# A change to a kernel

A Trainium2 kernel in raw Bass. Each change is traced through the code before it is run; then its result is given, and at the end why.

## The inputs

From the reference program:

~~~python
D_MODEL = 1024
BATCH = 1
SEQ = 512
DEPTH = 2
CHUNK = 64
NORM_EPS = 1e-6
L2_EPS = 1e-6
D_FF = 2816
MACARON_WEIGHT = 0.5
DN_HEADS = 4
DN_HEAD_DIM = 128
DN_WIDTH = DN_HEADS * DN_HEAD_DIM
CONV_K = 4
SWA_Q_HEADS = 8
SWA_KV_HEADS = 2
SWA_GROUP = SWA_Q_HEADS // SWA_KV_HEADS
SWA_HEAD_DIM = 64
SWA_Q_WIDTH = SWA_Q_HEADS * SWA_HEAD_DIM
SWA_KV_WIDTH = SWA_KV_HEADS * SWA_HEAD_DIM
SWA_WINDOW = 128
WINDOW_CHUNKS = SWA_WINDOW // CHUNK
ROPE_THETA = 10000.0
MIX_SPLIT_SIZES = (DN_WIDTH, DN_WIDTH, DN_WIDTH, DN_WIDTH, DN_HEADS, DN_HEADS,
                   SWA_Q_WIDTH, SWA_KV_WIDTH, SWA_KV_WIDTH, D_MODEL, D_MODEL)
MIX_IN_WIDTH = sum(MIX_SPLIT_SIZES)
kernel_name = "hybrid_gdn_swa_macaron_block"
_drawn_inputs = setup_inputs
def setup_inputs(seed: int = 0) -> dict:
    key = jax.random.key(seed)
    ks = jax.random.split(key, 24)
    f32 = jnp.float32
    def dense(k, fan_in, fan_out):
        return jax.random.normal(k, (DEPTH, fan_in, fan_out), f32) * fan_in ** -0.5
    def gain(k, n):
        return 1.0 + 0.02 * jax.random.normal(k, (DEPTH, n), f32)
    dt = jnp.exp(jax.random.uniform(ks[10], (DEPTH, DN_HEADS), f32, math.log(1e-3), math.log(1e-1)))
    return {
        "x": jax.random.normal(ks[0], (BATCH, SEQ, D_MODEL), f32),
        "ffn1_pre_norm": gain(ks[1], D_MODEL),
        "ffn1_w_in": dense(ks[2], D_MODEL, 2 * D_FF),
        "ffn1_w_out": dense(ks[3], D_FF, D_MODEL),
        "ffn1_post_norm": gain(ks[4], D_MODEL),
        "mix_pre_norm": gain(ks[5], D_MODEL),
        "mix_w_in": dense(ks[6], D_MODEL, MIX_IN_WIDTH),
        "dn_conv_w": jax.random.normal(ks[7], (DEPTH, CONV_K, 3 * DN_WIDTH), f32) * CONV_K ** -0.5,
        "dn_a_log": jnp.log(jax.random.uniform(ks[8], (DEPTH, DN_HEADS), f32, 1.0, 16.0)),
        "dn_dt_bias": dt + jnp.log(-jnp.expm1(-dt)),
        "dn_out_norm": gain(ks[9], DN_HEAD_DIM),
        "swa_sinks": jax.random.normal(ks[11], (DEPTH, SWA_Q_HEADS), f32),
        "w_branch_a": dense(ks[12], DN_WIDTH, D_MODEL),
        "w_branch_b": dense(ks[13], SWA_Q_WIDTH, D_MODEL),
        "mix_w_out": dense(ks[14], D_MODEL, D_MODEL),
        "mix_post_norm": gain(ks[15], D_MODEL),
        "ffn2_pre_norm": gain(ks[16], D_MODEL),
        "ffn2_w_in": dense(ks[17], D_MODEL, 2 * D_FF),
        "ffn2_w_out": dense(ks[18], D_FF, D_MODEL),
        "ffn2_post_norm": gain(ks[19], D_MODEL),
    }
def setup_inputs(seed=0):
    import zlib
    import numpy as np
    out = dict(_drawn_inputs(seed))
    spreads = {}
    factors = {'ffn1_post_norm': 2.955,
     'dn_out_norm': 8.839,
     'swa_sinks': 8.0,
     'ffn2_pre_norm': 4.145,
     'ffn2_post_norm': 16.281,
     'mix_post_norm': 3.0}
    for name, (base, spread) in spreads.items():
        noise = np.random.default_rng([zlib.crc32(name.encode()), seed]).standard_normal(out[name].shape)
        drawn = base * np.exp(spread * noise) if base else spread * noise
        out[name] = jnp.asarray(drawn.astype(out[name].dtype))
    for name, factor in factors.items():
        out[name] = (out[name] * factor).astype(out[name].dtype)
    return out
~~~

## The kernel

This version passes the check below. Parts that the changes do not touch are left out, as marked.

~~~python
import concourse.bass as bass
from concourse import mybir
from contextlib import ExitStack
DEPTH, SEQ, D, FF = 2, 512, 1024, 2816
P = 128
KT = D // P
FT = FF // P
TT = SEQ // P
CH = 64
NCH = SEQ // CH
H = 4
EPS = 1e-6
DK_SCALE = float(P) ** -0.5
SWA_SCALE = float(CH) ** -0.5
RING = 4
RAWS = 2
A_CHUNKS = (FT // 2) * (KT // 2)
B_CHUNKS = FT
M_CHUNKS = 56
LAST = 4
LAYER_CHUNKS = 2 * (A_CHUNKS + B_CHUNKS) + M_CHUNKS
CHUNK_A = (0, A_CHUNKS + B_CHUNKS + M_CHUNKS)
CHUNK_M = A_CHUNKS + B_CHUNKS
M_UNITS = 36 * 4 + 4 * 2 + 8 * 4 + 8
LAYER_UNITS = 2 * (4 * A_CHUNKS + B_CHUNKS) + M_UNITS
UNIT_A = (0, 4 * A_CHUNKS + B_CHUNKS + M_UNITS)
UNIT_M = 4 * A_CHUNKS + B_CHUNKS
FFN_TILES, M_TILES = 2 * FT, 16
LAYER_TILES = 2 * FFN_TILES + M_TILES
TILE_A = (0, FFN_TILES + M_TILES)
TILE_M = FFN_TILES
HALVES = range(16, 20)
def ends(L, n):
    return L == DEPTH - 1 and n == 2
def m_unit(j):
    return UNIT_M + (4 * j if j < 16 else 64 + 2 * (j - 16) if j < 20 else 72 + 4 * (j - 20) if j < 48 else 184 + (j - 48))
G_PRE = (0, 16, 8)
C_CONV = 24
C_ONORM = 72
C_ALOG, C_DT, C_SINK = 73, 77, 81
C_BA = 85
NPAR = C_BA + 64
K_ID, K_ONE, K_TRI, K_STRICT, K_ROT = (P * i for i in range(5))
# ... lines 44 to 46 left out
K_LEV = K_I8 + 8
LEVELS = (4, 5)
TOP = LEVELS[-1]
K_UP, K_BLK = K_LEV + 64 * len(LEVELS), K_LEV + 64 * len(LEVELS) + 64
NCONST = K_BLK + 64
SB = 16
# ... lines 53 to 103 left out
MIX_STEPS = mix_steps()
# ... lines 105 to 139 left out
def count_uses():
    seen, use = {b: 0 for b in (2, 3, 4, 5, 6, 7)}, {}
    for j in range(M_CHUNKS):
        for step in MIX_STEPS[j]:
            for b in banks_of(step):
                use[step, b] = seen[b]
                seen[b] += 1
    for h in range(1, 4):
        use[("lst", h), 5] = use[("lst", 0), 5]
    return use, seen
USE, USES = count_uses()
def block_cols(v, lev, odd):
    s = 1 << lev
    names = " ".join("pabcd"[:len(v.shape) - 1])
    w = v.rearrange(f"{names} (n o s) -> {names} n o s", o=2, s=s)
    return w[:, :, odd, :] if len(v.shape) == 2 else w[:, :, :, odd, :]
def half_cols(v, lev):
    return v.rearrange("p (c n s) -> p c n s", c=8, s=1 << lev)
class Signal:
    def __init__(self, handle, per, grant=0):
        self.h, self.per, self.grant = handle, per, grant
    def at(self, layer, n):
        return layer * self.per + (n + self.grant)
def trunk(nc, wstream, xin, par, gpost, consts, rope, out):
    f32, f32r = mybir.dt.float32, mybir.dt.float32r
    ALU, ACT, AX = mybir.AluOpType, mybir.ActivationFunctionType, mybir.AxisListType
    ctx = ExitStack()
    with ctx:
# ... lines 168 to 170 left out
        def at(name, shape, off, dt=f32):
            return nc.alloc_sbuf_tensor_at(name, shape, dt, offset=base + int(off))
        X_AT, HHI_AT, HLO_AT = 0, 16 * kb, 60 * kb
# ... lines 174 to 181 left out
        tmp = at("tmp", [P, 6, SEQ], 184 * kb)
# ... lines 183 to 185 left out
        def small(name, cols, dt=f32):
            off = free[0]
            free[0] += -(-cols // 8) * 32
            return at(name, [P, cols], off, dt)
# ... lines 190 to 193 left out
        ssx, msx, rx = small("ssx", 4), small("msx", 4), small("rx", 4)
        neghalf, half = small("neghalf", 4), small("half", 16)
# ... lines 196 to 211 left out
        Z = at("Z", [P, 16, CH], 48 * kb)
        S = at("S", [P, H, P], 48 * kb)
# ... lines 214 to 222 left out
        NN = at("NN", [P, 16, P], 60 * kb)
# ... lines 224 to 236 left out
        z = at("z", [P, H, SEQ], 144 * kb)
        gates = at("gates", [P, 16, SEQ], 72 * kb)
        yahi = at("yahi", [P, 4, SEQ], 24 * kb, f32r)
        yalo = at("yalo", [P, 4, SEQ], 32 * kb, f32r)
        ybhi = at("ybhi", [P, 4, SEQ], 8 * kb, f32r)
        yblo = at("yblo", [P, 4, SEQ], 40 * kb, f32r)
        m1 = [at("m1a", [P, 4, SEQ], 0), at("m1b", [P, 4, SEQ], 16 * kb)]
        ps = ctx.enter_context(nc.psum_tensor("ps", [P, 8 * SEQ], f32))
        def bank(b, lo=0, n=SEQ, p0=0, p1=P):
            return ps[p0:p1, b * SEQ + lo:b * SEQ + lo + n]
        x_home = nc.dram_tensor("x_home", [P, TT, D], f32).ap()
        dg_home = nc.dram_tensor("dg_home", [8, 16, SB, SB], f32).ap()
        sol_home = nc.dram_tensor("sol_home", [8, 16, SB, SB], f32).ap()
        def sem(name, per, grant=0):
            return Signal(ctx.enter_context(nc.semaphore(name)), per, grant)
        raw_ready = [sem(f"raw_ready{i}", LAYER_CHUNKS // RING * 16) for i in range(RING)]
        hi_done = sem("hi_done", LAYER_CHUNKS)
        split_done = sem("split_done", LAYER_CHUNKS, 4)
        gemm_done = sem("gemm_done", LAYER_UNITS, 16)
        tile_read = sem("tile_read", LAYER_TILES, 8)
        par_in, con_in = sem("par_in", 0), sem("con_in", 0)
        id_in, g_in = sem("id_in", 0), sem("g_in", 48)
        x_in = [sem(f"x_in{i}", 0) for i in range(TT)]
        prepared = sem("prepared", 0)
        y_done = sem("y_done", 9)
        ysq_done = sem("ysq_done", 12)
        msy_done = sem("msy_done", 12)
        ry_done = sem("ry_done", 12)
        yg_done = sem("yg_done", 24)
        x_new = sem("x_new", 24)
        xsq_done = sem("xsq_done", 12, 4)
        msx_done = sem("msx_done", 12, 4)
        rx_done = sem("rx_done", 12, 4)
        xs_done = sem("xs_done", 24, 8)
        turned = sem("turned", 24, 8)
        u_hi = sem("u_hi", 48, 16)
        u_lo = sem("u_lo", 48, 16)
        m_read = sem("m_read", 38)
        ff_tanh = sem("ff_tanh", 2 * FT)
        h_hi = sem("h_hi", 2 * FT)
        h_lo = sem("h_lo", 2 * FT)
        dve_link = sem("dve_link", DVE_LINKS)
        act_link = sem("act_link", ACT_LINKS)
        pool_link = sem("pool_link", POOL_LINKS)
        pe_begun, pool_begun = sem("pe_begun", 0), sem("pool_begun", 0)
        misc = {b: sem(f"misc{b}", USES[b]) for b in USES}
        misc_out = {b: sem(f"misc_out{b}", USES[b], 1) for b in USES}
        x_out = sem("x_out", 16)
        x_back = sem("x_back", 16)
# ... lines 286 to 341 left out
        def chunks(v):
            return v.rearrange("p (n c) -> p n c", c=CH)
        def attn_in(i):
            return sq[:, :, i, :] if i < 4 else chunks(sk[:, :])
        def many(v, n):
            return v.rearrange("p (a c) -> p a c", a=1).to_broadcast([P, n, 64])
        def pc(layer, col, n=1):
            return prm[:, bass.ds(layer * NPAR + col, n)]
        def tile_pair(t):
            return ps[:, t * D:(t + 1) * D]
        def slot_of(t, half):
            return tmp[:, 2 * (t % 2) + half, :]
        def turned_at(h, k, lo=0, n=2 * P):
            return bank(4 * h + 2 * (k // 4) + k % 2, (k % 4) // 2 * 2 * P + lo, n)
        def stage_gain(st, L, k):
            return pc(L, G_PRE[st] + k)
# ... lines 358 to 371 left out
            def load(L, c, s, cols=1024):
                s = (s + 3) % RING
                sp.wait_ge(split_done.h, split_done.at(L, c + 3 - RAWS + 1))
                sp.dma_start(raw[:, s % RAWS, 0:cols], wstream[L * LAYER_CHUNKS + (c + 3)][:, 0:cols]).then_inc(raw_ready[s].h, 16)
            def ffn(L, f):
                with sp.Fori(0, FT // 2) as it:
                    for s in range(4):
                        load(L, it * 4 + (CHUNK_A[f] + s), CHUNK_A[f] + s)
                for i in range(B_CHUNKS - 3 * ends(L, 2 * f)):
                    load(L, CHUNK_A[f] + A_CHUNKS + i, CHUNK_A[f] + A_CHUNKS + i)
# ... lines 382 to 407 left out
        def _(pe):
            pe.sem_inc(gemm_done.h, 16)
            def mm3(o, s, w, bhi, blo, first, last):
                lh, ll = whi[:, s, w * P:(w + 1) * P], wlo[:, s, w * P:(w + 1) * P]
                pe.matmul(o, lh, bhi, start=first, stop=False)
                pe.matmul(o, lh, blo, start=False, stop=False)
                return pe.matmul(o, ll, bhi, start=False, stop=last)
            def turn_tile(L, st, t):
                h, lo = t // 2, t % 2 * P
                for half in range(2):
                    pe.wait_ge(xs_done.h, xs_done.at(L, 8 * (st - 1) + 2 * t + half + 1))
                    if t % 2 == 0 and half == 0 and (L or st):
                        pe.wait_ge(yg_done.h, yg_done.at(L, 8 * (st - 1) + 4 * h + 4))
                    for q in range(4):
                        last = pe.transpose(turned_at(h, 4 * half + q, lo, P), slot_of(t, half)[:, q * P:(q + 1) * P], ident)
                    last.then_inc(turned.h, 1)
# ... lines 424 to 441 left out
            def out_stage(L, n, c, kn, shi, slo, before):
                def part(k, t):
                    s, tok = (c + k) % RING, slice(t * P, (t + 1) * P)
                    for half in range(2):
                        o, w = bank(2 * t + half), slice(half * SEQ, half * SEQ + SEQ)
                        if k == 0:
                            before(0, 2 * t + half)
                        pe.matmul(o, shi[:, k, tok], whi[:, s, w], start=k == 0, stop=False)
                        pe.matmul(o, shi[:, k, tok], wlo[:, s, w], start=False, stop=False)
                        last = pe.matmul(o, slo[:, k, tok], whi[:, s, w], start=False, stop=k == kn - 1)
                    return last
                for k in range(kn - LAST):
                    pe.wait_ge(split_done.h, split_done.at(L, c + k + 1))
                    before(k, None)
                    for t in (2, 3, 0, 1):
                        last = part(k, t)
                    last.then_inc(gemm_done.h, 1)
                end = range(kn - LAST, kn)
                for t in range(2):
                    for k in end:
                        if t == 0:
                            pe.wait_ge(split_done.h, split_done.at(L, c + k + 1))
                            before(k, None)
                        last = part(k, t)
                    last.then_inc(y_done.h, 1)
                part(end[0], 2)
                part(end[0], 3).then_inc(gemm_done.h, 1)
                for k in end[1:]:
                    last = part(k, 2)
                last.then_inc(y_done.h, 1)
                if not ends(L, n):
                    turn_tile(L, n + 1, 0)
                for k in end[1:]:
                    last = part(k, 3)
                    last.then_inc(gemm_done.h, 1)
                    if k == end[1] and not ends(L, n):
                        turn_tile(L, n + 1, 1)
            def chunk(L, c, s, outs, ks, bhi, blo, k0, kn, before=None):
                pe.wait_ge(split_done.h, split_done.at(L, c + 1))
                for m, o in enumerate(outs):
                    if before is not None:
                        before(m)
                    for i, k in enumerate(ks):
                        last = mm3(o, s, i * len(outs) + m, bhi[:, k, :], blo[:, k, :], k == k0, k == kn - 1)
                    last.then_inc(gemm_done.h, 1)
            def ffn(L, f):
                def group_in(it, odd):
                    for s in range(4):
                        def before(m, s=s):
                            if s == 0 and not (isinstance(it, int) and it == 1):
                                pe.wait_ge(tile_read.h, tile_read.at(L, it * 4 + (TILE_A[f] - 8 + m + 1)))
                        chunk(L, it * 4 + (CHUNK_A[f] + s), (CHUNK_A[f] + s) % RING, [bank(4 * odd + m) for m in range(4)],
                              (2 * s, 2 * s + 1), uhi, ulo, 0, KT, before)
                def before_out(k, b):
                    if b is None:
                        pe.wait_ge(h_lo.h, h_lo.at(L, f * FT + k + 1))
                    else:
                        pe.wait_ge(tile_read.h, tile_read.at(L, TILE_A[f] + (36 + b - 4 if b >= 4 else 40 + b) + 1))
                first_group(L, 2 * f, CHUNK_A[f])
                group_in(1, 1)
                group_in(2, 0)
                with pe.Fori(3, FT // 2 - 1, 2) as it:
                    group_in(it, 1)
                    group_in(it + 1, 0)
                out_stage(L, 2 * f, CHUNK_A[f] + A_CHUNKS, FT, hhi, hlo, before_out)
            def use(L, step, b):
                pe.wait_ge(misc_out[b].h, misc_out[b].at(L, USE[step, b]))
            def done(ins, b):
                ins.then_inc(misc[b].h, 1)
            def free_of_waits():
                pe.sem_inc(pe_begun.h, 1)
            def mixer(L):
                def got(step, b):
                    pe.wait_ge(misc_out[b].h, misc_out[b].at(L, USE[step, b] + 1))
                def half(v, a, i):
                    return v[CH * a:CH * a + CH, i, :]
                def do(step):
# ... lines 519 to 693 left out
                    elif k == "sv":
# ... lines 695 to 703 left out
                        for h in range(H):
                            last = pe.matmul(bank(4, h * P, P), Zf[:, 4 * t + h, :], vtm[:, t, h, :], start=True, stop=t == 0)
                            if t:
                                last = pe.matmul(bank(4, h * P, P), wneg[:, h, P * t:P * t + P], S[:, h, :], start=False, stop=True)
                        done(last, 4)
                    elif k == "so":
                        t = step[1]
                        if t:
                            use(L, step, 7)
                            free_of_waits()
                            for h in range(H):
                                last = pe.matmul(bank(7, h * P, P), kq[:, 1, h, P * t:P * t + P], S[:, h, :], start=True, stop=True)
                            done(last, 7)
                        use(L, step, 6)
# ... lines 718 to 720 left out
                        for h in range(H):
                            last = pe.matmul(bank(6, h * P, P), attnT[:, 4 * t + h, :], vn[:, h, :], start=True, stop=True)
                        done(last, 6)
                        if t < TT - 1:
                            use(L, step, 4)
                            for h in range(H):
                                last = pe.matmul(bank(4, h * P, P), ktl[:, t, h, :], vn[:, h, :], start=True, stop=True)
                            done(last, 4)
                    elif k == "otr":
# ... lines 730 to 742 left out
                        def before(m, i=i, g0=g0):
                            if i == 0:
                                prev = (g0 + m - 4 if g0 <= 16 else 14 + m if g0 == 18 and m > 1 else 16 + m if g0 == 18 else g0 + m - 4)
                                pe.wait_ge(m_read.h, m_read.at(L, prev + 1))
                                if g0 == 18 and m > 1:
                                    pe.wait_ge(misc_out[m].h, misc_out[m].at(L, USES[m]))
                        chunk(L, c, c % RING, [bank(m) for m in range(nt)], (2 * i, 2 * i + 1), uhi, ulo, 0, KT, before)
                    elif j >= 40:
                        grp, i = (j - 40) // 2, j % 2
                        y = (ybhi, yblo) if grp < 2 else (yahi, yalo)
                        def before(m, grp=grp, i=i):
                            if i == 0 and grp == 0:
                                pe.wait_ge(m_read.h, m_read.at(L, 34 + m + 1))
                            elif i == 0:
                                pe.wait_ge(tile_read.h, tile_read.at(L, TILE_M + 4 * grp + m - 4 + 1))
                            if m == 0 and grp % 2 == 0:
                                pe.wait_ge(ys_lo.h, ys_lo.at(L, 4 * (grp // 2) + 2 * i + 2))
                        chunk(L, c, c % RING, [bank(m) for m in range(4)], (2 * i, 2 * i + 1), *y, 0, 4, before)
                    for step in MIX_STEPS[j]:
                        do(step)
                def before_out(k, b):
                    if b is None:
                        pe.wait_ge(mg_lo.h, mg_lo.at(L, k + 1))
                    elif b >= 4:
                        pe.wait_ge(misc_out[b].h, misc_out[b].at(L, USES[b]))
                    else:
                        pe.wait_ge(tile_read.h, tile_read.at(L, TILE_M + 12 + b + 1))
                out_stage(L, 1, CHUNK_M + 48, KT, uhi, ulo, before_out)
            pe.wait_ge(id_in.h, 16)
            turn_tile(0, 0, 0)
            turn_tile(0, 0, 1)
            for L in range(DEPTH):
                ffn(L, 0)
                mixer(L)
                ffn(L, 1)
        @block.scalar
        def _(act):
            def split(s, slot_free, cols=1024):
                act.wait_ge(raw_ready[s].h, slot_free[0])
                act.wait_ge(gemm_done.h, slot_free[1])
                act.activation(whi[:, s, 0:cols], raw[:, s % RAWS, 0:cols], ACT.Copy).then_inc(hi_done.h, 1)
            def turn(L, c4):
                return L * (LAYER_CHUNKS // RING * 16) + c4
            linked = [0]
            def link(L, ins):
                linked[0] += 1
                ins.then_inc(act_link.h, 1)
                act.wait_ge(act_link.h, act_link.at(L, linked[0]))
            squares = [0]
            def y_square(L, n, t, unit):
                if t < 3:
                    act.wait_ge(y_done.h, y_done.at(L, 3 * n + t + 1))
                else:
                    act.wait_ge(gemm_done.h, gemm_done.at(L, unit + LAST))
                if t:
                    act.wait_ge(ysq_done.h, ysq_done.at(L, 4 * n + t))
                act.activation(junk[:, 0, :], tile_pair(t), ACT.Square, accum_out=ssy[:, t:t + 1]).then_inc(ysq_done.h, 1)
            def x_square(L, st, t):
                if L or st:
                    act.wait_ge(x_new.h, x_new.at(L, 8 * (st - 1) + 2 * t + 2))
                else:
                    act.wait_ge(x_in[t].h, 16)
                if t:
                    act.wait_ge(xsq_done.h, xsq_done.at(L, 4 * (st - 1) + t))
                act.activation(junk[:, 1, :], x[:, t, :], ACT.Square, accum_out=ssx[:, t:t + 1]).then_inc(xsq_done.h, 1)
            def x_scale(L, st, t):
                act.wait_ge(rx_done.h, rx_done.at(L, 4 * (st - 1) + t + 1))
                if t >= 2:
                    act.wait_ge(turned.h, turned.at(L, 8 * (st - 1) + 2 * (t - 2) + 2))
                for half in range(2):
                    act.activation(slot_of(t, half), x[:, t, half * SEQ:(half + 1) * SEQ], ACT.Copy, scale=rx[:, t:t + 1]) \
                       .then_inc(xs_done.h, 1)
            def u_round(L, st, h):
                for k in range(KT):
                    act.wait_ge(turned.h, turned.at(L, 8 * (st - 1) + 4 * h + 3 + k // 4))
                    if k >= 2:
                        act.wait_ge(u_lo.h, u_lo.at(L, 16 * (st - 1) + 8 * h + k - 1))
                    act.activation(uhi[:, k, 2 * P * h:2 * P * h + 2 * P], turned_at(h, k), ACT.Copy, scale=stage_gain(st, L, k)) \
                       .then_inc(u_hi.h, 1)
            def next_split(L, c, q, unit):
                split((c + q) % RING, (turn(L, 16 * ((c + q) // RING + 1)), gemm_done.at(L, unit + q + 1)))
            def boundary(L, n, c, unit):
                if ends(L, n):
                    for t in range(TT):
                        y_square(L, n, t, unit)
                    return
                L1, st = (L, n + 1) if n < 2 else (L + 1, 0)
                y_square(L, n, 0, unit)
                x_square(L1, st, 0)
                y_square(L, n, 1, unit)
                next_split(L, c, 0, unit)
                x_square(L1, st, 1)
                x_scale(L1, st, 0)
                y_square(L, n, 2, unit)
                x_scale(L1, st, 1)
                u_round(L1, st, 0)
                next_split(L, c, 1, unit)
                y_square(L, n, 3, unit)
                next_split(L, c, 2, unit)
                x_square(L1, st, 2)
                next_split(L, c, 3, unit)
                x_scale(L1, st, 2)
                x_square(L1, st, 3)
                x_scale(L1, st, 3)
                u_round(L1, st, 1)
            def group_out(L, f, it, odd):
                for i in range(2):
                    act.wait_ge(gemm_done.h, gemm_done.at(L, it * 16 + (UNIT_A[f] + 12 + 2 * i + 1)))
                    act.activation(tmp[:, 4 + i, :], bank(4 * odd + 2 * i), ACT.Tanh, scale=0.5).then_inc(ff_tanh.h, 1)
                for i in range(2):
                    act.wait_ge(tile_read.h, tile_read.at(L, it * 4 + (TILE_A[f] + 2 * i + 2)))
                    act.activation(hhi[:, bass.ds(it * 2 + i, 1), :].rearrange("p a s -> p (a s)") if not isinstance(it, int)
                                   else hhi[:, 2 * it + i, :], tmp[:, 2 + i, :], ACT.Copy, scale=0.5).then_inc(h_hi.h, 1)
            def ffn(L, f):
                def slot(it, s):
                    c = CHUNK_A[f] + s + 3
                    split(c % RING, (turn(L, it * 16 + 16 * (c // RING + 1)), gemm_done.at(L, it * 16 + (UNIT_A[f] + 4 * s))))
                def group(it, odd):
                    for s in range(4):
                        slot(it, s)
                    group_out(L, f, it, odd)
                for s in range(1, 4):
                    slot(0, s)
                group_out(L, f, 0, 0)
                group(1, 1)
                group(2, 0)
                with act.Fori(3, FT // 2 - 1, 2) as it:
                    group(it, 1)
                    group(it + 1, 0)
                ub = UNIT_A[f] + 4 * A_CHUNKS
                for i in range(B_CHUNKS - 3):
                    c = CHUNK_A[f] + A_CHUNKS + i + 3
                    split(c % RING, (turn(L, 16 * (c // RING + 1)), gemm_done.at(L, ub + i)))
                    if i == 10 and f == 0:
                        act.activation(bab[:, :].rearrange("p (k c) -> p k c", c=16)[:, :, 0:8], pc(L, C_BA, 64).rearrange("p (k c) -> p k c", c=8),
                                       ACT.Copy).then_inc(ba_hi.h, 1)
                boundary(L, 2 * f, CHUNK_A[f] + A_CHUNKS + B_CHUNKS, ub + B_CHUNKS - LAST)
            def mixer(L):
                def ready(step, b):
                    act.wait_ge(misc[b].h, misc[b].at(L, USE[step, b] + 1))
                def do(step):
# ... lines 884 to 902 left out
                    elif k == "conv":
# ... lines 904 to 906 left out
                        if i >= 2:
                            act.wait_ge(silu_done.h, silu_done.at(L, i - 1))
                        act.activation(tmp[:, 4 + i % 2, :], cv[:, h, 0:SEQ], ACT.Copy, scale=pc(L, C_CONV + 4 * i)).then_inc(tap0.h, 1)
                    elif k == "silu":
                        i = step[1]
                        act.wait_ge(conv_done.h, conv_done.at(L, i + 1))
                        act.activation(tmp[:, i % 2, :], tmp[:, 4 + i % 2, :], ACT.Tanh, scale=0.5).then_inc(c_tanh.h, 1)
                    elif k == "gprep":
                        act.activation(ealog[:, :], pc(L, C_ALOG, 4), ACT.Exp).then_inc(ea_done.h, 1)
# ... lines 916 to 947 left out
                    elif k == "lst":
# ... lines 949 to 952 left out
                        if h >= 2:
                            act.wait_ge(l_stat.h, l_stat.at(L, h - 1))
                        act.activation(tmp[:, 2 + h % 2, :], kq[:, 1, h, :], ACT.Square).then_inc(l_sq.h, 1)
                    elif k == "invp":
                        i, lev, b = step[1], step[2], banks_of(step)[0]
# ... lines 958 to 1017 left out
                    elif k == "so":
                        t = step[1]
                        if t:
                            ready(step, 7)
                            for h in range(H):
                                last = act.activation(tmp[:, 2, h * P:(h + 1) * P], bank(7, h * P, P), ACT.Copy,
                                                      scale=exs[:, 4 * t + h:4 * t + h + 1])
                            last.then_inc(misc_out[7].h, 1)
# ... lines 1026 to 1028 left out
                        for h in range(H):
                            last = act.activation(tmp[:, 3, h * P:(h + 1) * P], o[:, t, h, :], ACT.Square,
                                                  accum_out=sso[:, 4 * t + h:4 * t + h + 1])
                        last.then_inc(sso_done.h, 1)
                    elif k == "zsilu":
                        i = step[1]
                        act.wait_ge(m_read.h, m_read.at(L, 18 + i + 1))
                        if i >= 2:
                            act.wait_ge(z_done.h, z_done.at(L, i - 1))
                        act.activation(tmp[:, i % 2, :], z[:, i, :], ACT.Tanh, scale=0.5).then_inc(z_tanh.h, 1)
                    elif k == "ybs":
                        t = step[1]
# ... lines 1041 to 1045 left out
                        if h == 0:
                            act.wait_ge(misc_out[4].h, misc_out[4].at(L, USE[("otr", TT - 1), 4] + 1))
                        act.activation(yahi[:, h, :].rearrange("p (t c) -> p t c", c=P), o[:, :, h, :], ACT.Copy, scale=0.5).then_inc(ys_hi.h, 1)
                    elif k == "evac" and step[1] >= 46:
                        i = step[1] - 46
                        act.wait_ge(mg_done.h, mg_done.at(L, i + 1))
                        act.activation(uhi[:, i, :], tmp[:, 4 + i % 2, :], ACT.Copy, scale=0.5).then_inc(mg_hi.h, 1)
                for j in range(1, 48):
                    c = CHUNK_M + j + 3
                    split(c % RING, (turn(L, 16 * (c // RING + 1)), gemm_done.at(L, m_unit(j))), 512 if j + 3 in HALVES else 1024)
                    for step in MIX_STEPS[j]:
                        do(step)
                for j in range(48, M_CHUNKS - 3):
                    c = CHUNK_M + j + 3
                    split(c % RING, (turn(L, 16 * (c // RING + 1)), gemm_done.at(L, m_unit(j))))
                boundary(L, 1, CHUNK_M + M_CHUNKS, m_unit(M_CHUNKS - LAST))
            def first_split(q):
                act.wait_ge(raw_ready[q].h, 16)
                if q >= RAWS:
                    act.wait_ge(split_done.h, split_done.at(0, q - RAWS + 1))
                act.activation(whi[:, q, :], raw[:, q % RAWS, :], ACT.Copy).then_inc(hi_done.h, 1)
            act.wait_ge(par_in.h, 16)
            x_square(0, 0, 0)
            x_square(0, 0, 1)
            x_scale(0, 0, 0)
            first_split(0)
            x_scale(0, 0, 1)
            u_round(0, 0, 0)
            first_split(1)
            x_square(0, 0, 2)
            first_split(2)
            x_square(0, 0, 3)
            x_scale(0, 0, 2)
            first_split(3)
            x_scale(0, 0, 3)
            u_round(0, 0, 1)
            for L in range(DEPTH):
                linked[0] = 0
                ffn(L, 0)
                mixer(L)
                ffn(L, 1)
                assert linked[0] == ACT_LINKS, f"ACT_LINKS {linked[0]}"
        @block.vector
        def _(dve):
            dve.sem_inc(split_done.h, 4)
            dve.sem_inc(tile_read.h, 8)
            for b in USES:
                dve.sem_inc(misc_out[b].h, 1)
            linked = [0]
            def link(L, ins):
                linked[0] += 1
                ins.then_inc(dve_link.h, 1)
                dve.wait_ge(dve_link.h, dve_link.at(L, linked[0]))
            def split(L, c, s, cols=1024):
                dve.wait_ge(hi_done.h, hi_done.at(L, c + 1))
                dve.tensor_tensor(wlo[:, s, 0:cols], raw[:, s % RAWS, 0:cols], whi[:, s, 0:cols].bitcast(f32), ALU.subtract) \
                   .then_inc(split_done.h, 1)
            def y_mean(L, n, t):
                w = 1.0 if n == 1 else 4.0
                dve.wait_ge(ysq_done.h, ysq_done.at(L, 4 * n + t + 1))
                dve.tensor_scalar(msy[:, t:t + 1], ssy[:, t:t + 1], w / D, w * EPS, ALU.mult, ALU.add).then_inc(msy_done.h, 1)
            def y_gain(L, n, t):
                if t == 0:
                    dve.wait_ge(g_in.h, g_in.at(L, 16 * (n + 1)))
                if t >= 2 and not ends(L, n):
                    dve.wait_ge(turned.h, turned.at(L, 8 * n + 2 * (t - 2) + 2))
                for half in range(2):
                    if t >= 2 and ends(L, n):
                        dve.wait_ge(x_new.h, x_new.at(L, 8 * n + 2 * (t - 2) + half + 1))
                    dve.tensor_tensor(slot_of(t, half), bank(2 * t + half), gain[:, half * SEQ:(half + 1) * SEQ], ALU.mult).then_inc(yg_done.h, 1)
            def x_add(L, n, t):
                dve.wait_ge(ry_done.h, ry_done.at(L, 4 * n + t + 1))
                if n == 1 and t == 0:
                    dve.wait_ge(x_back.h, x_back.at(L, 16))
                for half in range(2):
                    dve.wait_ge(yg_done.h, yg_done.at(L, 8 * n + 2 * t + half + 1))
                    xt = x[:, t, half * SEQ:(half + 1) * SEQ]
                    dve.scalar_tensor_tensor(xt, slot_of(t, half), ry[:, t:t + 1], xt, ALU.mult, ALU.add).then_inc(x_new.h, 1)
            def x_mean(L, st, t):
                dve.wait_ge(xsq_done.h, xsq_done.at(L, 4 * (st - 1) + t + 1))
                dve.tensor_scalar(msx[:, t:t + 1], ssx[:, t:t + 1], 1.0 / D, EPS, ALU.mult, ALU.add).then_inc(msx_done.h, 1)
            def u_rest(L, st, h):
                for k in range(KT):
                    c = slice(2 * P * h, 2 * P * h + 2 * P)
                    dve.wait_ge(u_hi.h, u_hi.at(L, 16 * (st - 1) + 8 * h + k + 1))
                    dve.scalar_tensor_tensor(ulo[:, k, c], turned_at(h, k), stage_gain(st, L, k), uhi[:, k, c].bitcast(f32), ALU.mult,
                                             ALU.subtract).then_inc(u_lo.h, 1)
            def boundary(L, n, c):
                if ends(L, n):
                    for t in range(TT):
                        y_mean(L, n, t)
                        y_gain(L, n, t)
                        x_add(L, n, t)
                    return
                L1, st = (L, n + 1) if n < 2 else (L + 1, 0)
                y_mean(L, n, 0)
                y_gain(L, n, 0)
                x_add(L, n, 0)
                y_mean(L, n, 1)
                y_gain(L, n, 1)
                x_mean(L1, st, 0)
                x_add(L, n, 1)
                split(L, c, c % RING)
                x_mean(L1, st, 1)
                y_mean(L, n, 2)
                y_gain(L, n, 2)
                u_rest(L1, st, 0)
                split(L, c + 1, (c + 1) % RING)
                x_add(L, n, 2)
                y_mean(L, n, 3)
                split(L, c + 2, (c + 2) % RING)
                x_mean(L1, st, 2)
                y_gain(L, n, 3)
                x_add(L, n, 3)
                split(L, c + 3, (c + 3) % RING)
                x_mean(L1, st, 3)
                u_rest(L1, st, 1)
            def group_out(L, f, it, odd):
                for i in range(2):
                    dve.wait_ge(ff_tanh.h, ff_tanh.at(L, it * 2 + (f * FT + i + 1)))
                    dve.scalar_tensor_tensor(tmp[:, i, :], tmp[:, 4 + i, :], 1.0, bank(4 * odd + 2 * i), ALU.add, ALU.mult).then_inc(tile_read.h, 1)
                    dve.wait_ge(gemm_done.h, gemm_done.at(L, it * 16 + (UNIT_A[f] + 12 + 2 * i + 2)))
                    dve.wait_ge(tile_read.h, tile_read.at(L, it * 4 + (TILE_A[f] + 2 * i + 1)))
                    dve.tensor_tensor(tmp[:, 2 + i, :], tmp[:, i, :], bank(4 * odd + 2 * i + 1), ALU.mult).then_inc(tile_read.h, 1)
                for i in range(2):
                    dve.wait_ge(h_hi.h, h_hi.at(L, it * 2 + (f * FT + i + 1)))
# ... lines 1172 to 1176 left out
            def ffn(L, f):
                def group(it, odd):
                    for s in range(4):
                        split(L, it * 4 + (CHUNK_A[f] + s + 3), (CHUNK_A[f] + s + 3) % RING)
                    group_out(L, f, it, odd)
                for s in range(1, 4):
                    split(L, CHUNK_A[f] + s + 3, (CHUNK_A[f] + s + 3) % RING)
                group_out(L, f, 0, 0)
                group(1, 1)
                group(2, 0)
                with dve.Fori(3, FT // 2 - 1, 2) as it:
                    group(it, 1)
                    group(it + 1, 0)
                for i in range(B_CHUNKS - 3):
                    c = CHUNK_A[f] + A_CHUNKS + i + 3
                    split(L, c, c % RING)
                    if i == 10 and f == 0:
                        dve.wait_ge(ba_hi.h, ba_hi.at(L, 1))
                        both = bab[:, :].rearrange("p (k c) -> p k c", c=16)
                        dve.tensor_tensor(both[:, :, 8:16], pc(L, C_BA, 64).rearrange("p (k c) -> p k c", c=8), both[:, :, 0:8].bitcast(f32),
                                          ALU.subtract).then_inc(ba_lo.h, 1)
                boundary(L, 2 * f, CHUNK_A[f] + A_CHUNKS + B_CHUNKS)
            def mixer(L):
                def ready(step, b):
                    dve.wait_ge(misc[b].h, misc[b].at(L, USE[step, b] + 1))
                def got(step, b):
                    dve.wait_ge(misc_out[b].h, misc_out[b].at(L, USE[step, b] + 1))
                def cols(v, lo, n, w, p0=0, p1=P):
                    return v[p0:p1, lo:lo + n].rearrange("p (a c) -> p a c", c=1).to_broadcast([p1 - p0, n, w])
                def do(step):
                    k = step[0]
                    if k == "ba":
                        ready(step, 5)
                        dve.tensor_copy(tmp[0:16, 2, :], bank(5, 0, SEQ, 0, 16)).then_inc(misc_out[5].h, 1)
                    elif k == "bat":
                        ready(step, 5)
# ... lines 1213 to 1231 left out
                    elif k == "evac" and step[1] >= 38:
# ... lines 1233 to 1242 left out
                        else:
# ... lines 1244 to 1248 left out
                            dve.wait_ge(tile_read.h, tile_read.at(L, TILE_M + 8 + i + 1))
                            dve.tensor_tensor(tmp[:, 4 + i % 2, :], tmp[:, 4 + i % 2, :], m1[i // 4][:, i % 4, :], ALU.add).then_inc(mg_done.h, 1)
                            dve.wait_ge(mg_hi.h, mg_hi.at(L, i + 1))
                            dve.scalar_tensor_tensor(ulo[:, i, :], tmp[:, 4 + i % 2, :], 0.5, uhi[:, i, :].bitcast(f32), ALU.mult,
# ... lines 1253 to 1315 left out
                    elif k == "solve":
                        dve.wait_ge(tri_in.h, tri_in.at(L, 16))
                        dve.wait_ge(sol_init.h, sol_init.at(L, 1))
                        X = sol[:, 0:SB * SB].rearrange("p (i j) -> p i j", j=SB)
# ... lines 1320 to 1353 left out
                    elif k == "rope":
# ... lines 1355 to 1359 left out
                        if i < 4:
                            dve.tensor_tensor(attn_in(i), chunks(tmp[:, 2 + i % 2, :]), chunks(tmp[:, i % 2, :]), ALU.add).then_inc(roped.h, 1)
                        else:
                            dve.tensor_tensor(skz[0:CH, 0, :], tmp[0:CH, 2, :], tmp[0:CH, 0, :], ALU.add)
                            dve.tensor_tensor(skz[CH:P, 1, :], tmp[CH:P, 2, :], tmp[CH:P, 0, :], ALU.add).then_inc(roped.h, 1)
                        dve.wait_ge(roped.h, roped.at(L, i + 1))
                        dve.sem_inc(misc_out[b].h, 1)
# ... lines 1367 to 1388 left out
                    elif k == "so":
# ... lines 1390 to 1406 left out
                        else:
                            got(step, 7)
                            dve.tensor_tensor(o[:, t, :, :], src, tmp[:, 2, :].rearrange("p (h d) -> p h d", d=P), ALU.add) \
                               .then_inc(misc_out[6].h, 1)
                    elif k == "on":
# ... lines 1412 to 1424 left out
                                                 z[:, :, t * P:(t + 1) * P], ALU.mult, ALU.mult).then_inc(misc_out[4].h, 1)
                    elif k == "zsilu":
                        i = step[1]
                        dve.wait_ge(z_tanh.h, z_tanh.at(L, i + 1))
                        dve.scalar_tensor_tensor(z[:, i, :], tmp[:, i % 2, :], 1.0, z[:, i, :], ALU.add, ALU.mult).then_inc(z_done.h, 1)
                    elif k == "ybs":
                        t = step[1]
                        dve.wait_ge(ys_hi.h, ys_hi.at(L, t + 1))
                        dve.tensor_tensor(yblo[:, t, :], yb[:, t, :], ybhi[:, t, :].bitcast(f32), ALU.subtract).then_inc(ys_lo.h, 1)
                    elif k == "yas":
                        h = step[1]
                        dve.wait_ge(ys_hi.h, ys_hi.at(L, 4 + h + 1))
                        dve.scalar_tensor_tensor(yalo[:, h, :].rearrange("p (t c) -> p t c", c=P), o[:, :, h, :], 0.5,
                                                 yahi[:, h, :].rearrange("p (t c) -> p t c", c=P).bitcast(f32), ALU.mult, ALU.subtract) \
                           .then_inc(ys_lo.h, 1)
                for j in range(1, 48):
                    c = CHUNK_M + j + 3
                    split(L, c, c % RING, 512 if j + 3 in HALVES else 1024)
                    for step in MIX_STEPS[j]:
                        do(step)
                for j in range(48, M_CHUNKS - 3):
                    c = CHUNK_M + j + 3
                    split(L, c, c % RING)
                boundary(L, 1, CHUNK_M + M_CHUNKS)
            dve.wait_ge(par_in.h, 16)
            x_mean(0, 0, 0)
            x_mean(0, 0, 1)
            split(0, 0, 0)
            u_rest(0, 0, 0)
            split(0, 1, 1)
            x_mean(0, 0, 2)
            split(0, 2, 2)
            x_mean(0, 0, 3)
            split(0, 3, 3)
            u_rest(0, 0, 1)
            dve.wait_ge(con_in.h, 16)
            for L in range(DEPTH):
                linked[0] = 0
                ffn(L, 0)
                mixer(L)
                ffn(L, 1)
                assert linked[0] == DVE_LINKS, f"DVE_LINKS {linked[0]}"
        @block.gpsimd
        def _(pool):
            pool.memset(neghalf[:, :], -0.5)
            pool.memset(half[:, :], 0.5).then_inc(prepared.h, 1)
            pool.wait_ge(prepared.h, 1)
            linked = [0]
            def y_power(L, n, t):
                pool.wait_ge(msy_done.h, msy_done.at(L, 4 * n + t + 1))
                pool.tensor_tensor(ry[:, t:t + 1], msy[:, t:t + 1], neghalf[:, 0:1], ALU.pow).then_inc(ry_done.h, 1)
            def x_power(L, st, t):
                pool.wait_ge(msx_done.h, msx_done.at(L, 4 * (st - 1) + t + 1))
                pool.tensor_tensor(rx[:, t:t + 1], msx[:, t:t + 1], neghalf[:, 0:1], ALU.pow).then_inc(rx_done.h, 1)
            def boundary(L, n):
                if ends(L, n):
                    for t in range(TT):
                        y_power(L, n, t)
                    return
                L1, st = (L, n + 1) if n < 2 else (L + 1, 0)
                for what, t in ((y_power, 0), (y_power, 1), (x_power, 0), (x_power, 1), (y_power, 2), (y_power, 3), (x_power, 2), (x_power, 3)):
                    if what is y_power:
                        y_power(L, n, t)
                    else:
                        x_power(L1, st, t)
            def load_gain(L, n):
                pool.dma_start(gain[:, :], gpost[3 * L + n]).then_inc(g_in.h, 16)
            def mixer(L):
                def do(step):
# ... lines 1494 to 1550 left out
                    elif k == "rope":
                        i = step[1]
                        if i == 0:
                            pool.wait_ge(rope_in.h, rope_in.at(L, 16))
                            pool.wait_ge(silu_done.h, silu_done.at(L, 12))
                        if i >= 2:
                            pool.wait_ge(roped.h, roped.at(L, i - 1))
                        pool.wait_ge(m_read.h, m_read.at(L, (12 + i if i < 4 else 16) + 1))
                        pool.tensor_tensor(chunks(tmp[:, i % 2, :]), attn_in(i), chunks(rcs[:, 0, :]), ALU.mult).then_inc(rot_cos.h, 1)
                pool.wait_ge(u_lo.h, u_lo.at(L, 16))
                pool.sem_inc(pool_begun.h, 1)
                pool.dma_start(x_home, x[:, :, :]).then_inc(x_out.h, 16)
                pool.dma_start(rcs[:, :, :], rope).then_inc(rope_in.h, 16)
                pool.memset(cv[:, :, 0:3], 0.0).then_inc(pad_zero.h, 1)
                pool.memset(attnT[:, :, 0:CH], 0.0).then_inc(a_zero.h, 1)
                pool.memset(skz[:, :, :], 0.0).then_inc(skz_zero.h, 1)
                for j in range(M_CHUNKS):
                    for step in MIX_STEPS[j]:
                        do(step)
                    if j == 47:
                        pool.wait_ge(mg_done.h, mg_done.at(L, 8))
                        pool.wait_ge(gemm_done.h, gemm_done.at(L, m_unit(44)))
                        pool.wait_ge(x_out.h, x_out.at(L, 16))
                        pool.sem_inc(pool_begun.h, 1)
                        pool.dma_start(x[:, :, :], x_home).then_inc(x_back.h, 16)
                        pool.wait_ge(misc_out[4].h, misc_out[4].at(L, USE[("otr", TT - 1), 4] + 1))
                        load_gain(L, 1)
            load_gain(0, 0)
            for t in range(TT):
                x_power(0, 0, t)
            for L in range(DEPTH):
                boundary(L, 0)
                mixer(L)
                boundary(L, 1)
                pool.wait_ge(yg_done.h, yg_done.at(L, 16))
                load_gain(L, 2)
                boundary(L, 2)
                if L < DEPTH - 1:
                    pool.wait_ge(yg_done.h, yg_done.at(L, 24))
                    load_gain(L + 1, 0)
DVE_LINKS = 100
ACT_LINKS = 2
POOL_LINKS = 3
def constants():
    import numpy as np
    i = np.arange(P)
    c = np.zeros((P, NCONST), np.float32)
    c[:, K_ID:K_ID + P] = np.eye(P)
    c[:, K_ONE:K_ONE + P] = 1.0
    c[:, K_TRI:K_TRI + P] = i[:, None] <= i[None, :]
    c[:, K_STRICT:K_STRICT + P] = i[:, None] > i[None, :]
    half = CH // 2
    for m in range(P):
        d = m % CH
        c[m + half if d < half else m - half, K_ROT + m] = -1.0 if d < half else 1.0
    r, q = (i % CH)[:, None], np.arange(CH)[None, :]
    c[:, K_I64:K_I64 + 64] = r == q
    c[:, K_TRI64:K_TRI64 + 64] = r <= q
    c[:, K_M01:K_M01 + 64] = (i[:, None] < CH) | (r <= q)
    c[:16, K_I8:K_I8 + 8] = (i[:16, None] % 8) == np.arange(8)[None, :]
    c[:, K_UP:K_UP + 64] = (r // SB == q // SB) & (r < q)
    c[:, K_BLK:K_BLK + 64] = r // SB == q // SB
# ... lines 1613 to 1615 left out
    inv = np.float32(10000.0) ** (-np.arange(half, dtype=np.float32) / np.float32(half))
    ang = np.arange(SEQ, dtype=np.float32)[None, :] * inv.astype(np.float32)[:, None]
    rope = np.stack([np.tile(np.cos(ang), (4, 1)), np.tile(np.sin(ang), (4, 1))], 1)
    return c, np.ascontiguousarray(rope.astype(np.float32))
# ... lines 1620 to 1626 left out
        def put(w, k, tiles):
            b = np.stack([w[P * kk:P * kk + P, t] for kk in k for t in tiles], 1)
            ws[c[0], :, :b.shape[1] * P] = b.reshape(P, -1)
            c[0] += 1
        def ffn(w_in, w_out):
            for g in range(FT // 2):
                tiles = [np.arange(o + P * (2 * g + i), o + P * (2 * g + i) + P) for i in range(2) for o in (0, FF)]
                for s in range(4):
                    put(w_in, (2 * s, 2 * s + 1), tiles)
            for k in range(FT):
                put(w_out, (k,), cols(0, 8))
        def cols(o, n):
            return [np.arange(o + P * m, o + P * m + P) for m in range(n)]
# ... lines 1640 to 1673 left out
def kernel(**inputs):
# ... lines 1675 to 1684 left out
    for name, v in (("wstream", ws), ("x", x), ("par", par), ("gp", gp), ("con", con), ("rope", rope)):
        arrays[f"in_{name}_dram"] = v
        args.append(nc.dram_tensor(f"in_{name}_dram", v.shape, _mybir.dt.from_np(v.dtype), kind="ExternalInput").ap())
    args.append(nc.dram_tensor("out_0_dram", (TT, P, D), _mybir.dt.float32, kind="ExternalOutput").ap())
# ... lines 1689 to 1693 left out
~~~

## The check

Each version is built for the chip and then run in the instruction-level simulator with its race detector on. The run must end, and the outputs must be finite and agree with the reference within bounds. A version can fail by a data race, a semaphore race, a deadlock, NaN or inf, wrong values, a read of memory that it has not written, or a refusal by the build. The simulator fills memory that was never written with NaN and refuses most reads of bytes that still belong to an earlier tile.

## Change 1, to the kernel above

~~~diff
--- before.py
+++ after.py
@@ -13,6 +13,7 @@
 DK_SCALE = float(P) ** -0.5
 SWA_SCALE = float(CH) ** -0.5
 RING = 4
+AWAKE = (24, 3, 4)
 RAWS = 2
 A_CHUNKS = (FT // 2) * (KT // 2)
 B_CHUNKS = FT
@@ -768,9 +769,16 @@
                     else:
                         pe.wait_ge(tile_read.h, tile_read.at(L, TILE_M + 12 + b + 1))
                 out_stage(L, 1, CHUNK_M + 48, KT, uhi, ulo, before_out)
+            def keep_awake(n):
+                for _ in range(n):
+                    pe.matmul(bank(7, 0, P), tmp[:, 4, 0:P], tmp[:, 4, P:2 * P], start=True, stop=True)
+            pe.wait_ge(prepared.h, 2)
+            keep_awake(AWAKE[0])
             pe.wait_ge(id_in.h, 16)
             turn_tile(0, 0, 0)
+            keep_awake(AWAKE[1])
             turn_tile(0, 0, 1)
+            keep_awake(AWAKE[2])
             for L in range(DEPTH):
                 ffn(L, 0)
                 mixer(L)
@@ -1067,9 +1075,9 @@
             act.wait_ge(par_in.h, 16)
             x_square(0, 0, 0)
             x_square(0, 0, 1)
-            x_scale(0, 0, 0)
+            act.wait_ge(xs_done.h, xs_done.at(0, -8 + 2))
+            x_scale(0, 0, 1)
             first_split(0)
-            x_scale(0, 0, 1)
             u_round(0, 0, 0)
             first_split(1)
             x_square(0, 0, 2)
@@ -1446,9 +1454,15 @@
                     c = CHUNK_M + j + 3
                     split(L, c, c % RING)
                 boundary(L, 1, CHUNK_M + M_CHUNKS)
+            dve.memset(tmp[:, 4, 0:2 * P], 0.0).then_inc(prepared.h, 1)
+            def x_scale(t):
+                dve.wait_ge(rx_done.h, rx_done.at(0, t - 4 + 1))
+                for half in range(2):
+                    dve.tensor_scalar(slot_of(t, half), x[:, t, half * SEQ:(half + 1) * SEQ], rx[:, t:t + 1], None, ALU.mult).then_inc(xs_done.h, 1)
             dve.wait_ge(par_in.h, 16)
             x_mean(0, 0, 0)
             x_mean(0, 0, 1)
+            x_scale(0)
             split(0, 0, 0)
             u_rest(0, 0, 0)
             split(0, 1, 1)
@@ -1575,9 +1589,9 @@
                         pool.dma_start(x[:, :, :], x_home).then_inc(x_back.h, 16)
                         pool.wait_ge(misc_out[4].h, misc_out[4].at(L, USE[("otr", TT - 1), 4] + 1))
                         load_gain(L, 1)
-            load_gain(0, 0)
             for t in range(TT):
                 x_power(0, 0, t)
+            load_gain(0, 0)
             for L in range(DEPTH):
                 boundary(L, 0)
                 mixer(L)
~~~

### Trace

1. The diff, hunk by hunk.
 - `AWAKE = (24, 3, 4)`: a new constant.
 - PE prologue: `keep_awake(n)` issues matmuls into `bank(7, 0, P)` that read `tmp[:, 4, 0:P]` and `tmp[:, 4, P:2 * P]`. They follow a new `pe.wait_ge(prepared.h, 2)`, and the batches are 24, 3 and 4.
 - ScalarE prologue: `x_scale(0, 0, 0)` goes. A wait on `xs_done` comes in, and `x_scale(0, 0, 1)` moves ahead of `first_split(0)`.
 - VectorE prologue: a memset of `tmp[:, 4, 0:2 * P]` increments `prepared`. A local `x_scale(0)` writes `tmp` slots 0 and 1 and increments `xs_done` twice.
 - GpSimd: `load_gain(0, 0)` moves behind the four `x_power` calls. It touches `gain` and `g_in`.

2. Operands of `keep_awake`. `tmp` is f32 by the default of `at`, so both operands are f32 `[128, 128]` at partition 0. The output is 128 fp32 columns of PSUM bank 7, inside one 2 KiB bank. With `start=True, stop=True` nothing is accumulated onto earlier contents. The operands are legal.

3. Who writes `tmp[:, 4, 0:256]` before the first read? `dve.memset(tmp[:, 4, 0:2 * P], 0.0).then_inc(prepared.h, 1)` does. The PE waits for 2, and `prepared` has two printed increments: this one and `pool.memset(half[:, :], 0.5).then_inc(prepared.h, 1)`. The value 2 needs both, whatever their order, so the PE read is ordered after the memset. Zeros go in, so no NaN comes out.

4. Can a later write to `tmp[:, 4]` overtake the dummy reads? The next printed writer is ScalarE `group_out(L, f, 0, 0)`, `tmp[:, 4 + i, :]`. It waits on `gemm_done` at `UNIT_A[0] + 12 + 1` plus the grant of 16, that is 29. Those increments hang on real matmuls issued after `keep_awake`. The Trainium skill's TensorE page states that matmuls start and end in program order, so the dummy reads are over. This closes.

5. Does bank 7 collide with a reader? In the prologue `turn_tile(0, 0, 0)` and `turn_tile(0, 0, 1)` have h = 0, so `turned_at(0, k)` uses banks 0 to 3. `u_round(0, 0, 0)` and `u_rest(0, 0, 0)` read those four banks only. Bank 7 first carries data for h = 1, k = 5 and 7. Any transposes for tiles 2 and 3 come after the dummies on the PE queue; `first_group` is left out, but it is called inside `ffn`, after the last `keep_awake`. A reader of bank 7 waits for `turned` counts that such transposes post, and the PE's writes here, matmuls and transposes, land in issue order. No conflict appears.

6. `xs_done` now has two incrementing engines. Grant is 8 and per is 24, and the grant is matched by the `8 * (st - 1)` offset for layer 0, stage 0, so counting starts at 0. VectorE posts 1 and 2 from `x_scale(0)`. ScalarE runs `act.wait_ge(xs_done.h, xs_done.at(0, -8 + 2))`, which is 0 - 6 + 8 = 2, and only then posts 3 and 4 for tile 1. The PE waits for 1 and 2 for tile 0, and 3 and 4 for tile 1. Can ScalarE's increments satisfy the waits for 1 or 2? No: they are ordered behind both VectorE increments. This semaphore closes.

7. Operands of the new VectorE `x_scale(0)`. `dve.wait_ge(rx_done.h, rx_done.at(0, t - 4 + 1))` gives -3 + 4 = 1, the first `x_power`. `x[:, 0]` was loaded before `xsq_done` 1, because ScalarE waits on `x_in[0]`. Then `x_mean` waits on `xsq_done`, the pool waits on `msx_done`, and VectorE waits on `rx_done`. The chain covers both `x` and `rx[:, 0:1]`. The write goes to `tmp` slots 0 and 1, while ScalarE tile 1 writes slots 2 and 3. `x_scale` for tile 2 keeps its wait on `turned` 2 before reusing slots 0 and 1. This closes.

8. Is there a cycle? ScalarE performs squares 0 and 1 with no wait on VectorE. VectorE performs means 0 and 1. The pool performs powers 0 and 1. VectorE scales tile 0, ScalarE passes value 2 and scales tile 1, then `first_split(0)` feeds `split(0, 0, 0)`. The PE transposes after `prepared` 2 and `id_in`, neither of which depends on the PE. Pool powers 2 and 3 wait on means 2 and 3, which follow `u_rest(0, 0, 0)`, and that needs only tiles 0 and 1. No cycle.

9. The moved `load_gain(0, 0)`. It is still the first increment of `g_in`; `y_gain(0, 0, 0)` waits for `at(0, 16)` = 16, met by that DMA. The next load, inside `mixer(0)`, comes behind `boundary(0, 0)` and layer waits. `x_power` does not read `gain`. This closes.

10. The other waiter on `prepared`. The pool opens with `pool.memset(neghalf[:, :], -0.5)`, then `pool.memset(half[:, :], 0.5).then_inc(prepared.h, 1)`, then `pool.wait_ge(prepared.h, 1)`. Before the change the printed lines held one increment, so the value 1 meant that the pool memset had completed. Now VectorE's memset posts 1 to the same semaphore. What orders the two increments? VectorE reaches its memset after `split_done`, `tile_read` and `misc_out` increments, with no printed wait on the pool. The pool memset waits on nothing from VectorE.

11. Can the pool wait therefore be met by the wrong increment? Yes. With VectorE first, `prepared` is 1 while the pool's memset of `half` may be in flight. The pool passes its wait without its own memsets being proved complete. It then reads `neghalf[:, 0:1]` in `x_power`. The later wait on `msx_done` leads back to VectorE and ScalarE, not to the pool memsets. So the wait of 1 can be met by either of two unordered increments.

12. Could queue order rescue it? The GPSIMD page of the Trainium skill says each core starts instruction N+1 when it finishes its share of N, and each core keeps its own 16 partitions. The values of `neghalf` may thus come out right on the chip. That does not change the semaphore: the threshold 1 no longer identifies one producer. The PE's wait for 2 is sound, but it does nothing for the pool's wait for 1.

13. Weighing. Dummy matmuls, `xs_done`, slots, banks and the gain move all close. The fault left is `pool.wait_ge(prepared.h, 1)` beside two unordered increments of `prepared`, one from GpSimd and one from VectorE, at the start of the run. It stands on every schedule as an ambiguity, whichever increment lands first. A data race on `neghalf` or `half` would be only its consequence. The forecast is a semaphore race on `prepared`.

Verdict before the run: it fails with a semaphore race (chance of passing: 13 in 100).

### Result

The version failed with a semaphore race.

~~~text
SemaphoreRace: DVE (I-13520) increments semaphore 116:prepared from 1 to 2 and is not ordered after Pool (I-16463)'s wait for it >= 1, which can be met by Pool (I-16461) (incremented it to 1) and also by this update: on hardware the wait may pass after either.
~~~

## Trying a fix

Steps 10 to 13 of the trace already found this fault. In the message, Pool I-16461 is the memset of `half`, I-16463 is `pool.wait_ge(prepared.h, 1)`, and DVE I-13520 is the new memset raising 116:prepared from 1 to 2. A repair must order that increment after Pool's.

~~~diff
--- before.py
+++ after.py
@@ -1455,4 +1455,5 @@
                     split(L, c, c % RING)
                 boundary(L, 1, CHUNK_M + M_CHUNKS)
+            dve.wait_ge(prepared.h, 1)
             dve.memset(tmp[:, 4, 0:2 * P], 0.0).then_inc(prepared.h, 1)
             def x_scale(t):
~~~

With the VectorE wait, only Pool's increment can give the first count, and VectorE's comes after the increment that Pool's wait counted. The total stays 2, so the PE's wait still needs both. Pool's memsets depend on no engine, so the wait closes no cycle, and no semaphore or space is added. The two writers of `xs_done` are ordered by ScalarE's wait for 2. The remaining risk is a second fault that the early stop hid. Chance of passing: 88 in 100.

The patched version passed the check.

The run confirms that waiting for Pool's count first closes the race, and it showed no second fault; the patched version was not run on a chip. "A repair must order that increment after Pool's" is too strong: a semaphore of its own for the zeros would do. So the patch cures with more order than the data need, giving up the overlap of VectorE's memset with Pool's two.

## Why change 1 failed

An increment that a wait did not count is safe when it is ordered after the wait, or after the increments that the wait counted. The message states the first half; the patch uses the second. Before the change a single printed producer protected the wait.

Whether a chip would be harmed is unclear (not run): `x_power`, the first printed reader of `neghalf`, runs on the same partitions, after `msx_done`.

The trace in hindsight. Step 10 decided it, by finding the old `pool.wait_ge(prepared.h, 1)` beside two unordered increments; step 11 drew the consequence. Recounted numbers hold: 13 + 16 = 29 for `gemm_done`, -6 + 8 = 2 for `xs_done`, -3 + 4 = 1 for `rx_done`, and bank 7 for k = 5 and 7.

The patched version keeps the PE's wait for 2, so its pass supports step 3 in the simulator; the dummy matmuls, bank 7, the split `xs_done` producers and the moved `load_gain(0, 0)` also stand there unchanged. Step 5 rested partly on the left-out `first_group`, as it said. Step 12's remark on the chip stays open.

To carry over. When a change adds an increment to an existing semaphore, list every wait already on it: an older wait for a lower value may now be met by the new, unordered producer, even if the new wait for the sum is sound.
